# A change to a kernel

A Trainium2 kernel in Tile. Each change is traced through the code before it is run; then its result is given, and at the end why.

## The inputs

From the reference program:

~~~python
D_MODEL = 1024
BATCH = 1
SEQ = 1024
DEPTH = 1
GM_WIDTH = 1024
GM_GROUPS = 8
GM_GROUP_DIM = GM_WIDTH // GM_GROUPS
GM_CHUNK = 128
MLA_HEADS = 16
MLA_NOPE = 64
MLA_ROPE = 32
MLA_V = 64
MLA_Q_LORA = 384
MLA_KV_LORA = 256
ROPE_THETA = 10000.0
Q_BLOCK = 128
MEM_LEN = 256
MEM_HEADS = 4
MEM_HEAD_DIM = D_MODEL // MEM_HEADS
N_GROUPS = 8
EXPERTS_PER_GROUP = 8
N_EXPERTS = N_GROUPS * EXPERTS_PER_GROUP
TOP_K = 2
D_EXPERT = 256
MOE_BLOCK = 128
DEEPNORM_ALPHA = (2 * DEPTH) ** 0.25
DEEPNORM_BETA = (8 * DEPTH) ** -0.25
LN_EPS = 1e-5
RMS_EPS = 1e-6
MAX_POS_OFFSET = 2048
IN_SPLITS = (
    GM_WIDTH,
    2 * GM_WIDTH,
    2 * GM_WIDTH + MLA_Q_LORA,
    2 * GM_WIDTH + MLA_Q_LORA + MLA_KV_LORA,
    2 * GM_WIDTH + MLA_Q_LORA + MLA_KV_LORA + MLA_ROPE,
    2 * GM_WIDTH + MLA_Q_LORA + MLA_KV_LORA + MLA_ROPE + D_MODEL,
)
IN_COLS = IN_SPLITS[-1] + D_MODEL
kernel_name = "hybrid_gmlp_mla_memxattn_hmoe_deepnorm"
_first_inputs = setup_inputs
~~~

The reference program's inputs, by name, type and shape:

~~~text
x: float32 [1, 1024, 1024]
mem: float32 [1, 256, 1024]
positions: int32 [1, 1024]
w_in: float32 [1, 1024, 4768]
b_in: float32 [1, 4768]
gm_ln_g: float32 [1, 1024]
gm_ln_b: float32 [1, 1024]
gm_w_s: float32 [1, 8, 128, 128]
gm_b_s: float32 [1, 8, 128]
w_gm_out: float32 [1, 1024, 1024]
mla_q_norm_g: float32 [1, 384]
mla_kv_norm_g: float32 [1, 256]
w_uq: float32 [1, 384, 1536]
w_uk: float32 [1, 256, 1024]
w_uv: float32 [1, 256, 1024]
w_mla_out: float32 [1, 1024, 1024]
w_o: float32 [1, 1024, 1024]
ln1_g: float32 [1, 1024]
ln1_b: float32 [1, 1024]
w_mq: float32 [1, 1024, 1024]
w_mk: float32 [1, 1024, 1024]
w_mv: float32 [1, 1024, 1024]
w_mo: float32 [1, 1024, 1024]
ln2_g: float32 [1, 1024]
ln2_b: float32 [1, 1024]
w_group_router: float32 [1, 1024, 8]
b_group_router: float32 [1, 8]
w_expert_router: float32 [1, 1024, 64]
b_expert_router: float32 [1, 64]
w_exp_gate: float32 [1, 64, 1024, 256]
w_exp_up: float32 [1, 64, 1024, 256]
w_exp_down: float32 [1, 64, 256, 1024]
ln3_g: float32 [1, 1024]
ln3_b: float32 [1, 1024]
~~~

## The kernel

This version passes the check below. Parts that the changes do not touch are left out, as marked.

~~~python
import math
import contextlib
from contextlib import ExitStack
import numpy as np
import concourse.bacc as _bacc
import concourse.bass as bass
import concourse.tile as tile
from concourse import mybir
from concourse.bass_utils import run_bass_kernel_spmd
from concourse.masks import make_identity
F32 = mybir.dt.float32
FR = mybir.dt.float32r
I32 = mybir.dt.int32
# ... lines 14 to 16 left out
AX = mybir.AxisListType
PSUM = bass.MemoryType.PSUM
DRAM = bass.MemoryType.DRAM
# ... lines 20 to 24 left out
NP = NE // 2
# ... lines 26 to 37 left out
class Act:
    def __init__(self, pool, name, n=8, quad=False):
        pools = pool if isinstance(pool, list) else [pool]
        self.t = [pools[j % len(pools)].tile([128, 2048], FR, name=f"{name}{j}", tag="act") for j in range(n)]
# ... lines 42 to 54 left out
class K:
# ... lines 56 to 65 left out
    def pool(self, name, bufs=1, space=None, side=None):
# ... lines 67 to 85 left out
    def load_w(self, src, n, split=True):
# ... lines 87 to 89 left out
        w = self.wp.tile([128, 2, 1024], FR, name="wsp", tag="wsp")
        self.split(w[:, 0, :n], w[:, 1, :n], raw[:, :n])
        return w
    def mm3(self, out, ah, al, bh, bl, start, stop):
        mm = self.nc.tensor.matmul
        mm(out, ah, bh, start=start, stop=False)
        mm(out, ah, bl, start=False, stop=False)
        mm(out, al, bh, start=False, stop=stop)
# ... lines 98 to 137 left out
    def router_consts(self):
        nc, p = self.nc, self.cp
        ts = nc.vector.tensor_scalar
# ... lines 141 to 144 left out
        self.i8 = iota(8, "i8", -8)
# ... lines 146 to 152 left out
        self.up = p.tile([128, 128], FR, name="up")
        ts(self.up, jp, 0.0, None, op0=ALU.is_gt)
        self.ends = p.tile([NP, NP], FR, name="ends")
        ts(self.ends, jp[:NP, :NP], 0.0, None, op0=ALU.is_ge)
        self.ones = p.tile([128, 128], FR, name="ones")
        ts(self.ones, jp, 0.0, 1.0, op0=ALU.mult, op1=ALU.add)
# ... lines 159 to 162 left out
    def natural(self, ps, t, x, w, kts=range(8), nk=8):
# ... lines 164 to 169 left out
    def latents(self, xT, fill):
        nc = self.nc
        with ExitStack() as px:
# ... lines 173 to 229 left out
            def kr_extra(pt, sl):
# ... lines 231 to 237 left out
                self.split(kr[:64, 0].bitcast(FR), kr[:64, 1], t1)
# ... lines 239 to 288 left out
    def rope_tables(self):
        nc = self.nc
        pos_i = self.gp.tile([128, 1024], F32, name="pos_i", tag="g").bitcast(I32)
# ... lines 292 to 308 left out
    def proj_t(self, pss, w, nk, x):
        mm = self.nc.tensor.matmul
        hs = slice(0, 512), slice(512, 1024)
        for kt in range(nk):
            wh, wl = w(kt)
            st, sp = kt == 0, kt == nk - 1
            for h, ps in zip(hs, pss):
                mm(ps, wh, x.at(0, kt, h), start=st, stop=False)
            for h, ps in zip(hs, pss):
                mm(ps, wh, x.at(1, kt, h), start=False, stop=False)
            for h, ps in zip(hs, pss):
                mm(ps, wl, x.at(0, kt, h), start=False, stop=sp)
    def mla_proj(self, filler):
        nc = self.nc
        with ExitStack() as px:
# ... lines 324 to 329 left out
            def stage(pp):
                st = sp.tile([128, 2, 1024], FR, name="st", tag="st")
# ... lines 332 to 341 left out
            for j in range(4):
# ... lines 343 to 351 left out
                st = sp.tile([128, 2, 1024], FR, name="st", tag="st")
# ... lines 353 to 361 left out
            for g in range(2):
                w = self.load_w(self.i["w_vv"][g], 1024)
                for t in range(8):
# ... lines 365 to 368 left out
                    self.split(vt[:, :, 64:128].bitcast(FR), vt[:, :, 0:64], p3)
# ... lines 370 to 375 left out
    def mla_pools(self, px):
# ... lines 377 to 383 left out
        self.mk = mk = one.tile([128, 256], F32, name="mk")
        nc.gpsimd.memset(mk, 0.0)
        nc.gpsimd.affine_select(out=mk, in_=mk, pattern=[[1, 256]], compare_op=ALU.is_ge, fill=-BIG,
                                base=-128, channel_multiplier=-1)
        self.kts, self.vts, self.qts = [], [], []
        for b in range(3):
            kt = one.tile([97, 2, 1024], FR, name=f"kT{b}")
# ... lines 391 to 393 left out
            vt = one.tile([128, 8, 129], FR, name=f"vT{b}")
            nc.gpsimd.memset(vt[:, :, 128:129].bitcast(F32), 1.0)
            self.vts.append(vt)
            self.qts.append(one.tile([97, 2, 1024], FR, name=f"qT{b}"))
    def mla(self):
# ... lines 399 to 401 left out
        with ExitStack() as px:
            mtile = self.bank
            sm = self.mla_sm
            H = {}
# ... lines 406 to 417 left out
            def maxima(h, qb):
# ... lines 419 to 428 left out
                if c0:
                    nc.vector.tensor_reduce(out=pm[:, qb, 2:3], in_=p0, op=ALU.max, axis=AX.X)
# ... lines 431 to 434 left out
                if d:
                    nc.vector.tensor_reduce(out=pm[:, qb, 1:2], in_=p1[:, :d], op=ALU.max, axis=AX.X)
                if qb == 7:
                    mx = H[h]["mx"] = sm.tile([128, 8], F32, name="mx")
                    nc.vector.tensor_reduce(out=mx, in_=pm, op=ALU.max, axis=AX.X)
            def max_row(h):
# ... lines 441 to 443 left out
                mr = sm.tile([8, 128], FR, name="mr")
# ... lines 445 to 449 left out
            def scores(h, kb):
# ... lines 451 to 461 left out
                nc.vector.tensor_tensor(s[:, q0:q0 + dg], s[:, q0:q0 + dg], self.mk[:, 256 - dg:], op=ALU.add)
                e = ep.tile([128, 1024], F32, name="pe", tag="e")
                nc.scalar.activation(e[:, q0:], s[:, q0:], AF.Exp, scale=MLA_SCALE)
                pq = pp.tile([128, 2, 1024], FR, name="pq", tag="p")
                nc.scalar.activation(pq[:, 0, q0:], e[:, q0:], AF.Copy)
                H[h, kb] = (e, pq)
            def low(h, kb):
# ... lines 469 to 472 left out
            def values(h, kb):
                vt, pq = H[h]["v"], H.pop((h, kb))[1]
                if kb == 0:
                    H[h]["o"] = ps_o.tile([128, 1024], F32, name="po")
                    H[h]["ot"] = op.tile([65, 1024], F32, name="ot")
                po, ot = H[h]["o"], H[h]["ot"]
                for a, b in chunks(kb)[1]:
                    nc.tensor.matmul(po[0:65, a:b], vt[:, kb, 64:129], pq[:, 0, a:b], start=kb == 0, stop=False)
                    nc.tensor.matmul(po[0:64, a:b], vt[:, kb, 0:64], pq[:, 0, a:b], start=False, stop=False)
                    nc.tensor.matmul(po[0:65, a:b], vt[:, kb, 64:129], pq[:, 1, a:b], start=False,
                                     stop=kb == (3 if a < 512 else 4))
                if kb == 3:
                    nc.scalar.activation(ot[:, :512], po[:65, :512], AF.Copy)
                if kb == 4:
                    nc.scalar.activation(ot[:, 512:], po[:65, 512:], AF.Copy)
# ... lines 488 to 507 left out
            with tc.manual_schedule(engines={ET.PE, ET.Activation, ET.DVE, ET.Pool}):
                for i in range(-AHEAD, N):
# ... lines 510 to 513 left out
                    def put_low(at):
                        if lows == at and 0 <= i + 1 < N:
                            h, n = divmod(i + 1, 8)
                            low(h, KO[n])
# ... lines 518 to 547 left out
    def mem_kv(self, between):
        nc = self.nc
        mt = [self.pb.tile([128, 2048], FR, name=f"memT{j}", tag="act").rearrange("p (k n) -> p k n", k=8) for j in range(2)]
        for k in range(2):
            self.split(mt[0][:, 4 * k:4 * k + 4], mt[1][:, 4 * k:4 * k + 4], self.memr[:, k])
        for f in range(8):
# ... lines 554 to 558 left out
            self.split(st[:, 0].bitcast(FR), st[:, 1], ps[:, :256])
# ... lines 560 to 562 left out
        for sl in range(2):
            wts = [self.load_w(self.i["w_mv"][sl, kk], 1024) for kk in range(4)]
            for m in range(2):
# ... lines 566 to 570 left out
                self.split(st[:, 0].bitcast(FR), st[:, 1], ps)
                self.unit()
                self.defer(1, lambda m=m, sl=sl, st=st: nc.sync.dma_start(self.mv_d[m, :, :, sl * 512:(sl + 1) * 512], st))
    def gmlp(self, half):
        nc = self.nc
        one, sm = self.g1, self.gsm
        if half == 0:
# ... lines 578 to 582 left out
            self.wsT = one.tile([128, 2, 1024], FR, name="wsT")
# ... lines 584 to 593 left out
        vs = self.g1.tile([128, 2, 4, 1024], FR, name="vs", tag="vs")
# ... lines 595 to 628 left out
    def load_a(self, aT):
        for f in range(8):
            a = self.gp.tile([128, 1024], F32, name="al", tag="g")
# ... lines 632 to 676 left out
    def out_ln(self, aT, wname, res, gname, bname, dst, xT, loads=lambda: None):
        nc = self.nc
        with ExitStack() as px:
# ... lines 680 to 686 left out
            for sl in range(2):
# ... lines 688 to 692 left out
                for t in range(8):
                    ts = slice(t * 128, (t + 1) * 128)
# ... lines 695 to 715 left out
                    def turn(t=t, ts=ts, x=x):
                        nc.sync.dma_start(dst[t], x)
                        for q in range(2):
# ... lines 719 to 723 left out
                            self.last = self.split(xT.four(0, q, ts), xT.four(1, q, ts), p3)
                    self.defer(2, turn)
    def clear_y(self, pool):
# ... lines 727 to 729 left out
        for f in range(8):
            self.nc.sync.dma_start(y[f], z[:, None, :].to_broadcast([128, 8, 256]))
            yield
    def mem_attn(self, xT, qT, oT):
# ... lines 734 to 749 left out
        with ExitStack() as px:
# ... lines 751 to 753 left out
            def scores(h, half):
                if half == 0:
                    mk = kvp.tile([128, 2, 2, 256], FR, name="mk", tag="mk")
                    for f in range(2):
                        nc.sync.dma_start(mk[:, f].bitcast(F32), self.mk_d[2 * h + f])
                    mv = self.wp.tile([128, 2, 1024], FR, name="mv", tag="wsp")[:, 0].rearrange("p (m a n) -> p m a n", m=2, a=2)
                    for m in range(2):
                        nc.sync.dma_start(mv[:, m].bitcast(F32), self.mv_d[m][:, :, h * 256:(h + 1) * 256])
                    kv[h] = mk, mv
                mk, mv = kv[h]
                e4 = self.gp.tile([128, 1024], F32, name="e4", tag="g").rearrange("p (c n) -> p c n", c=4)
                for c2 in range(2):
                    ps = self.bank().rearrange("p (c n) -> p c n", c=2)
                    for c in range(2):
                        t = 4 * half + 2 * c2 + c
                        ts = slice(t * 128, (t + 1) * 128)
                        for f in range(2):
                            self.mm3(ps[:, c], qT.at(0, 2 * h + f, ts), qT.at(1, 2 * h + f, ts), mk[:, f, 0], mk[:, f, 1],
                                     f == 0, f == 1)
                    nm = sm.tile([128, 2], F32, name="nm")
                    nc.vector.tensor_reduce(out=nm, in_=ps, op=ALU.max, axis=AX.X)
# ... lines 775 to 784 left out
            def turn(e4):
                pT = self.wp.tile([128, 2, 1024], FR, name="pT", tag="wsp").rearrange("p m (a n) -> p m a n", a=2)
                for m in range(2):
                    pt = self.bank()
                    for c in range(4):
                        nc.tensor.transpose(pt[:, c * 128:(c + 1) * 128], e4[:, c, m * 128:(m + 1) * 128], self.ident)
                    self.split(pT[:, m, 0], pT[:, m, 1], pt)
                return pT
            def values(h, half, pT):
                mv = kv[h][1]
                for d in range(2):
                    po = self.bank()
                    dsl = slice(d * 128, (d + 1) * 128)
                    for m in range(2):
                        self.mm3(po, mv[:, m, 0, dsl], mv[:, m, 1, dsl], pT[:, m, 0], pT[:, m, 1], m == 0, m == 1)
                    hs = slice(half * 512, (half + 1) * 512)
                    self.split(oT.at(0, 2 * h + d, hs), oT.at(1, 2 * h + d, hs), po)
            E, P = {}, {}
            clear = self.clear_y(kvp)
            for i in range(10):
                if i < 8:
                    E[i] = scores(*divmod(i, 2))
                    next(clear)
                if i >= 2:
                    values(*divmod(i - 2, 2), P.pop(i - 2))
                if 1 <= i < 9:
                    P[i - 1] = turn(E.pop(i - 1))
    def logits_load(self):
        self.wr = self.load_w(self.i["w_r"], 576)
    def logits(self, x2T, t0, n):
        nc, wr = self.nc, self.wr
        ps = self.bank()
        m = n * 128
        hs = slice(t0 * 128, t0 * 128 + m)
        for kt in range(8):
            ks = slice(kt * 72, (kt + 1) * 72)
            self.mm3(ps[:72, :m], wr[:, 0, ks], wr[:, 1, ks], x2T.at(0, kt, hs), x2T.at(1, kt, hs), kt == 0, kt == 7)
        self.unit()
        lt = self.gp.tile([128, 1024], F32, name="lt", tag="g")
        self.last = nc.scalar.activation(lt[:72, :m], ps[:72, :m], AF.Identity, bias=self.rb)
        yield
        pl = self.bank()[:, :72 * n].rearrange("p (c n) -> p c n", c=n)
        for c in range(n):
            nc.tensor.transpose(pl[:, c], lt[:72, c * 128:(c + 1) * 128], self.ident[:72, :72])
        nc.vector.tensor_copy(self.L[:, t0:t0 + n], pl)
    def router_tiles(self, px):
# ... lines 831 to 846 stand in the diff
        stt, g, mm = nc.vector.scalar_tensor_tensor, nc.gpsimd, nc.tensor.matmul
        hs = slice(t0, t0 + nt)
        L = self.L[:, hs]
        n = [0]
        def t4(*d):
            n[0] += 1
            return p.tile([128, nt, *d], F32, name=f"rh{t0}_{n[0]}")
        def bc(c, d):
            return c[:, :, None].to_broadcast([128, nt, d])
        b8 = self.i8[:, None, :].to_broadcast([128, nt, 8])
        def first_max(v, j):
            m, at, c = self.mx[:, j, hs], t4(), t4(8)
            tr(out=m, in_=v, op=ALU.max, axis=AX.X)
            yield
            if nt > 2:
                tt(c, v, bc(m, 8), op=ALU.is_ge)
                yield
                tt(c, c, b8, op=ALU.mult)
            else:
                for t in range(nt):
                    stt(c[:, t], v[:, t], m[:, t:t + 1], self.i8, op0=ALU.is_ge, op1=ALU.mult)
            yield
            tr(out=at, in_=c, op=ALU.min, axis=AX.X)
            return at
        ga = yield from first_max(L[:, :, 0:8], 0)
        yield
        hi, gb, ipg = t4(), t4(), t4(NP)
        g.tensor_scalar(hi, ga, -4.0, None, op0=ALU.is_ge)
        g.tensor_scalar(ipg[:, :, 0], hi, float(NP), None, op0=ALU.mult)
        g.tensor_scalar(gb, ga, -8.0, None, op0=ALU.mult)
        g.tensor_tensor(gb, gb, ipg[:, :, 0], op=ALU.add)
        g.tensor_tensor(ipg, self.ip[:, None, :].to_broadcast([128, nt, NP]), bc(gb, NP), op=ALU.add)
        g.tensor_scalar(self.side[:, hs], hi, -2.0, 1.0, op0=ALU.mult, op1=ALU.add)
        pe = self.pe[:, hs]
        if nt > 2:
            o = t4(8)
            tt(o, b8, bc(ga, 8), op=ALU.is_equal)
            yield
            tt(pe.rearrange("p t (g j) -> p t g j", g=8), L[:, :, 8:72].rearrange("p t (g j) -> p t g j", g=8),
               o[:, :, :, None].to_broadcast([128, nt, 8, 8]), op=ALU.mult)
        else:
            for t in range(nt):
                stt(pe[:, t], self.g8, ga[:, t:t + 1], L[:, t, 8:72], op0=ALU.is_equal, op1=ALU.mult)
        yield
        es = t4(8)
        tr(out=es, in_=pe.rearrange("p t (g j) -> p t j g", g=8), op=ALU.add, axis=AX.X)
        yield
        for k in range(2):
            at = yield from first_max(es, 1 + k)
            yield
            if k == 0:
                o = t4(8)
                tt(o, b8, bc(at, 8), op=ALU.is_equal)
                yield
                stt(es, o, -BIG, es, op0=ALU.mult, op1=ALU.add)
            tt(self.oh[:, k, hs], ipg, bc(at, NP), op=ALU.is_equal)
            if k == 0:
                pp = self.bank_g()[:, :nt * NP].rearrange("p (t e) -> p t e", t=nt)
                for t in range(t0):
                    mm(pp, self.ones, self.M[:, t][:, None, :].to_broadcast([128, nt, NP]), start=t == 0, stop=False)
            yield
            g.tensor_tensor(self.V0[:, k, hs], self.oh[:, k, hs], bc(self.idv[:, 8 * k + t0:8 * k + t0 + nt], NP), op=ALU.mult)
        tt(self.M[:, hs], self.oh[:, 0, hs], self.oh[:, 1, hs], op=ALU.add)
        yield
        mm(pp, self.up, self.M[:, hs], start=t0 == 0, stop=False)
        for t in range(nt - 1):
            mm(pp[:, t + 1:], self.ones, self.M[:, t0 + t][:, None, :].to_broadcast([128, nt - 1 - t, NP]), start=False,
               stop=t == nt - 2)
        for k in range(2):
            tt(self.tmp[:, k, hs], self.oh[:, k, hs], pp, op=ALU.mult)
        yield
        for k in range(2):
            tr(out=self.rk[:, k, hs], in_=self.tmp[:, k, hs], op=ALU.add, axis=AX.X)
        yield
        for t in range(t0, t0 + nt, 2):
            for k in range(2):
                self.rank_onehot(k, t)
                for u in range(2):
                    mm(self.pv, self.R[k][t // 2][:, u], self.V0[:, k, t + u], start=k + t + u == 0, stop=k + t + u == 8)
                yield
# ... lines 927 to 934 stand in the diff
        ts(g, ps, -1024.0, -1024.0, op0=ALU.is_ge, op1=ALU.mult)
        self.indexed = self.nc.vector.scalar_tensor_tensor(gi, ps, 2048.0, g, op0=ALU.add, op1=ALU.add)
# ... lines 937 to 944 stand in the diff
    def router_weights(self, t0, nt):
        nc, p = self.nc, self.rp
        tt, stt = nc.vector.tensor_tensor, nc.vector.scalar_tensor_tensor
        hs = slice(t0, t0 + nt)
        gd, gs, ex = (p.tile([128, nt, n], F32, name=f"{c}{t0}") for c, n in (("gd", 8), ("gs", 1), ("ex", 1)))
        gs, ex = gs[:, :, 0], ex[:, :, 0]
        tt(gd, self.L[:, hs, 0:8], self.mx[:, 0, hs, None].to_broadcast([128, nt, 8]), op=ALU.subtract)
        tt(ex, self.mx[:, 2, hs], self.mx[:, 1, hs], op=ALU.subtract)
        nc.scalar.activation(gd, gd, AF.Exp)
        nc.scalar.activation(ex, ex, AF.Exp)
        yield
        nc.vector.tensor_reduce(out=gs, in_=gd, op=ALU.add, axis=AX.X)
        yield
        stt(gs, ex, 1.0, gs, op0=ALU.add, op1=ALU.mult)
        yield
        nc.vector.reciprocal(gs, gs)
        yield
        w = self.w
        tt(w[:, 0, hs], gs, self.side[:, hs], op=ALU.mult)
        yield
        tt(w[:, 1, hs], w[:, 0, hs], ex, op=ALU.mult)
        for k in range(2):
            tt(self.wt[:, k, hs], self.oh[:, k, hs], w[:, k, hs, None].to_broadcast([128, nt, NP]), op=ALU.mult)
        yield
        for k in range(2):
            self.split(self.W[k][:, hs, 0], self.W[k][:, hs, 1], self.wt[:, k, hs])
    def warm(self, n):
        R = self.R[0][0].rearrange("p t n -> p (t n)")
        p = self.eps_y.tile([128, 1024], F32, name="py", tag="py")
        for j in range(n):
            self.nc.tensor.matmul(p[:, :256], self.ones, R, start=True, stop=True)
    def router_masks(self):
        pw = self.bank_o()[:, :2 * NP]
        for n in range(16):
            if n == 8:
                yield
            t, k = divmod(n, 2)
            self.nc.tensor.matmul(pw, self.R[k][t // 2][:, t % 2], self.W[k][:, t].rearrange("p a n -> p (a n)"), start=n == 0, stop=n == 15)
# ... lines 983 to 1014 stand in the diff
        fl, sl, jj, ge = (p.tile([128, 2, 8], F32, name=n) for n in ("fl", "sl", "jj", "ge"))
        g.tensor_scalar(fl, self.rk, 128.0, None, op0=ALU.is_ge)
        for m in range(2, 8):
            g.tensor_scalar(ge, self.rk, 128.0 * m, None, op0=ALU.is_ge)
# ... lines 1019 to 1066 stand in the diff
        R = self.ep.tile([128, 2, 1024], FR, name="R", tag="ex", bufs=1).rearrange("p k (j t n) -> p k j t n", j=4, t=2)
        self.R = [[R[:, k, j] for j in range(4)] for k in range(2)]
        self.W = [self.ep.tile([128, 2, 256], FR, name=f"W{k}", tag="ehs").rearrange("p a n -> p (a n)").rearrange("p (t a n) -> p t a n", t=8, a=2)
                  for k in range(2)]
        one = px.enter_context(self.pool("exg"))
        self.xg = [one.tile([128, 1024], F32, name=f"xg{b}") for b in range(3)]
        self.ey = [one.tile([128, 1024], F32, name="ey")]
    def more_rows(self):
        big = self.rx.tile([128, 2048], FR, name="xys", tag="act").bitcast(F32)
        self.nc.gpsimd.memset(big[:, :1024], 0.0)
        self.xg.append(big[:, :1024])
        self.ey.append(big[:, 1024:])
    def expert_psum(self, px):
        self.eps_x = px.enter_context(self.pool("epx", 1, PSUM))
        self.eps_g = px.enter_context(self.pool("epg", 2, PSUM))
        self.eps_h = px.enter_context(self.pool("eph", 1, PSUM))
        self.eps_y = px.enter_context(self.pool("epy", 1, PSUM))
        self.eps_o = px.enter_context(self.pool("epo", 1, PSUM))
    def wload(self, src, pool):
        raw = pool.tile([128, 2048], FR, name="raw", tag="act").bitcast(F32)
        if len(src.shape) == 3:
            self.nc.sync.dma_start(raw.rearrange("p (k n) -> p k n", k=2), src)
        else:
            for c in self.halves(len(self.raws)):
                d = self.nc.sync.dma_start(raw[:, c], src[:, c])
        if self.behind is not None:
            self.tc.add_manual_dep(d.ins, self.behind.ins.name, mybir.DependencyInfo(mybir.DependencyClass.Sync, mybir.DependencyReason.DATA), reason="behind smaller transfers")
        return raw
    def gather(self, n, idx):
        xg = self.xg[n % 4]
        self.nc.gpsimd.indirect_dma_start(out=xg, out_offset=None, in_=self.x2_d.rearrange("t p d -> (t p) d"),
                                          in_offset=bass.IndirectOffsetOnAxis(ap=idx, axis=0),
                                          bounds_check=1023, oob_is_err=False)
        return xg
    def scatter(self, n, y, idx):
        s = self.nc.gpsimd.indirect_dma_start(out=self.y_d, out_offset=bass.IndirectOffsetOnAxis(ap=idx, axis=0),
                                          in_=y, in_offset=None, bounds_check=2047, oob_is_err=False)
        if 0 < n < NP - 1:
            self.tc.declare_no_dep(s.ins, self.scattered.ins, reason="rows of another pair")
        self.scattered = s
    def turn_x(self, xg, n=1):
        px = self.eps_x.tile([128, 1024], F32, name="px", tag="px")
        x = self.ep.tile([128, 2, 1024], FR, name="ex", tag="ex", bufs=1)
        for f in range(8):
            self.nc.tensor.transpose(px[:, f * 128:(f + 1) * 128], xg[:, f * 128:(f + 1) * 128], self.ident)
# ... lines 1112 to 1115 left out
    def gate_up(self, pg, x, w, c):
        for k in range(4):
            sl = slice(k * 512, (k + 1) * 512)
            xs = slice((4 * c + k) * 128, (4 * c + k + 1) * 128)
            self.mm3(pg, x[:, 0, xs], x[:, 1, xs], w[0][:, sl], w[1][:, sl], 4 * c + k == 0, 4 * c + k == 7)
    def bank_g(self):
        return self.eps_g.tile([128, 512], F32, name="pg", tag="pg")
    def bank_o(self):
        return self.eps_o.tile([128, 512], F32, name="pov", tag="pov")
    def hidden(self, pg, mask):
        nc = self.nc
        h = self.ep.tile([128, 256], F32, name="eh", tag="eh")
        nc.scalar.activation(h, pg[:, :256], AF.Silu)
        nc.vector.scalar_tensor_tensor(h, pg[:, 256:], mask, h, op0=ALU.mult, op1=ALU.mult)
        return h
    def turn_h(self, h):
# ... lines 1132 to 1134 left out
        hs = self.ep.tile([128, 2, 256], FR, name="ehs", tag="ehs")
# ... lines 1136 to 1144 left out
    def pair(self, n, xs, w, mask, sidx, xg, al, ahead, between=lambda: None, first=lambda: None):
        nc = self.nc
        h = []
        for b in range(2):
            pg = self.bank_g()
            for c in range(2):
# ... lines 1151 to 1157 left out
                self.gate_up(pg, xs, w(2 * b + c), c)
            h.append(self.hidden(pg, mask[:, b]))
# ... lines 1160 to 1165 left out
        py = self.eps_y.tile([128, 1024], F32, name="py", tag="py")
# ... lines 1167 to 1173 left out
        def store():
            y = self.ey[(n + 1) % 2] if n < NP else xg
            for c in (slice(0, 1024),) if n != NP - 1 else (slice(0, 512), slice(512, 1024)):
                nc.vector.scalar_tensor_tensor(y[:, c], xg[:, c], al, py[:, c], op0=ALU.mult, op1=ALU.add)
# ... lines 1178 to 1189 left out
        self.slots, self.holds = 7 * [self.pb], {}
# ... lines 1191 to 1197 left out
    def high(self, n):
        if n < min(len(self.src), 6 * NP):
            w = [self.pa[0].tile([128, 2048], FR, name="wh", tag="act")]
            for c in self.halves(n):
                self.nc.scalar.activation(w[0][:, c], self.raws[n][:, c], AF.Copy)
            self.ws[n] = w
    def low(self, n, eng, load=True):
        if n < min(len(self.src), 6 * NP):
            w = self.ws[n]
            w.append(self.pa[1].tile([128, 2048], FR, name="wl", tag="act"))
            for c in self.halves(n):
                eng.tensor_tensor(w[1][:, c], self.raws[n][:, c], w[0][:, c].bitcast(F32), op=ALU.subtract)
            if load:
                self.load(self.room(n))
    def room(self, n):
        return n + 12 - (n >= 7)
    def gathers(self):
        gi = self.main[0]
        return {i: self.gather(i, gi[:, i:i + 1]) for i in range(3)}
    def experts(self, rest, xg):
        nc, tc = self.nc, self.tc
        gi, si, al = self.main
        xs = {}
        xs[0] = self.turn_x(xg[0], 2)
        mask = self.main_mask
        ready = 0
        order = contextlib.ExitStack()
        ET = mybir.EngineType
        order.enter_context(tc.manual_schedule(engines={ET.PE, ET.Activation, ET.DVE, ET.Pool}))
        for i in range(NP):
            def ahead():
                nonlocal ready
                slow = lambda m: m % 6 == 5 and m < 6 * NP - 6
                m = ready + 2
                self.high(m + 1)
                if slow(m + 1):
                    self.low(m + 1, nc.gpsimd, False)
                if ready and not slow(m):
                    self.low(m, nc.vector)
                elif ready:
                    self.load(self.room(m))
                ready += 1
            def between():
                if i + 1 < NP:
                    xs[i + 1] = self.turn_x(xg[i + 1])
            def first():
                if 1 <= i and i + 3 < NP:
                    xg[i + 3] = self.gather(i + 3, gi[:, i + 3:i + 4])
# ... lines 1246 to 1252 stand in the diff
                next(over, None)
            if i == 20:
                rest.close()
                lgb = self.final_loads(self.ctx)
# ... lines 1257 to 1263 stand in the diff
                self.flush()
                self.post()
                self.src += [self.y_d.rearrange("(k t p) d -> t p k d", k=2, t=8)[t] for t in range(8)]
                self.load(self.room(ready + 1))
            self.pair(i, xs.pop(i), lambda c: self.ws[6 * i + c], mask[:, :, i:i + 1],
                      si[:, i:i + 1] if i < NP - 1 else None, xg[i], al[:, i:i + 1], ahead, between, first)
        self.flush()
        self.post()
        self.final()
        order.close()
        tc.no_sync_barrier()
        with tc.If(self.nb > 0):
            self.overflow()
    def select(self, idx):
        g = self.nc.gpsimd
        f = self.fin.tile([128, 1], F32, name="tok", bufs=1)
        self.sel = self.fin.tile([128, 1024], FR, name="sel", bufs=1)
        g.tensor_copy(f, idx)
        for t in range(8):
            g.tensor_scalar(self.sel[:, t * 128:(t + 1) * 128], self.i128, f, -128.0 * t, op0=ALU.subtract, op1=ALU.is_equal)
            yield
# ... lines 1285 to 1300 stand in the diff
                nc.vector.tensor_copy(oa, al[:, bass.ds(j, 1)])
                one = lambda a: a.rearrange("o p n -> (o p) n") if len(a.shape) == 3 else a.rearrange("o p c n -> (o p) c n")
                src = self.wparts(*(one(q[bass.ds(e + d, 1)]) for q in (gu, wd) for d in (0, NP)))
                self.src, self.raws, self.ws = src, [self.wload(q, self.pb) for q in src], {}
                xg = self.gather(0, og)
                x = self.turn_x(xg)
                n = iter(range(6))
                def ahead():
                    c = next(n, None)
                    if c is not None:
                        self.high(c)
                        self.low(c, nc.vector)
                ahead()
                self.pair(NP, x, lambda c: self.ws[c], om, os_, xg, oa, ahead)
                self.flush()
                self.post()
        self.scatter(NP - 1, self.ey[0], self.main[1][:, NP - 1:])
        self.final(False)
    def final_loads(self, px):
        nc = self.nc
        self.lgb = px.enter_context(self.pool("lgb", side="right")).tile([128, 2, 1024], F32, name="lgb")
        self.fin = px.enter_context(self.pool("fins", 8, side="right"))
        one = self.fin.tile([1, 128], F32, name="one", bufs=1)
        nc.gpsimd.memset(one, 1.0)
        for j, n in enumerate(("ln3_g", "ln3_b")):
            row = self.fin.tile([1, 1024], F32, name="row", bufs=1)
            nc.sync.dma_start(row, self.i[n])
            yield
            for q in range(2):
                c = slice(q * 512, (q + 1) * 512)
                pg = self.bank_g()
                nc.tensor.matmul(pg, one, row[:, c], start=True, stop=True)
                nc.scalar.activation(self.lgb[:, j, c], pg, AF.Copy)
    def final(self, first=True):
        nc, mm = self.nc, self.nc.tensor.matmul
        stt = nc.vector.scalar_tensor_tensor
        lg, lb = self.lgb[:, 0], self.lgb[:, 1]
        sm = self.fin
        halves = [slice(q * 512, (q + 1) * 512) for q in range(2)]
        nc.scalar.activation(sm.tile([128, 1], F32, name="fs"), self.i128[:, :1], AF.Sqrt)
        if first:
            y2 = self.ep.tile([128, 2, 1024], FR, name="ex", tag="ex", bufs=1)
            yl = self.ey[0]
            for c in halves:
                self.split(y2[:, 0, c], y2[:, 1, c], yl[:, c])
        def row_sum(t):
            if first:
                y = self.raws[6 * NP + t].rearrange("p (k n) -> p k n", k=2)
            else:
                y = self.pa[t % 2].tile([128, 2048], FR, name="fy", tag="act").bitcast(F32).rearrange("p (k n) -> p k n", k=2)
# ... lines 1351 to 1354 left out
            if first:
                for c in halves:
                    mm(ps[:, c], self.ident, y[:, 1, c], start=True, stop=False)
                    for j in range(2):
                        mm(ps[:, c], self.sel[:, t * 128:(t + 1) * 128], y2[:, j, c], start=False, stop=j == 1)
# ... lines 1360 to 1386 left out
def build(nc, tc, ctx, ins, out, upto=99):
# ... lines 1388 to 1412 left out
    with ExitStack() as dense:
# ... lines 1414 to 1444 left out
                        k.proj_in_t(xT, 9)
                        k.proj_in_t(xT, 10)
                        for j in range(4):
                            st(2 * j)
                            k.proj_in_t(xT, 11 + j)
                            st(2 * j + 1)
                        k.proj_in_t(xT, 15)
                        st = k.gmlp(1)
                        k.proj_in_t(xT, 16)
                        k.proj_in_t(xT, 17)
                        for j in range(4):
                            st(2 * j)
                            k.proj_in_t(xT, 18 + j)
                            st(2 * j + 1)
                        k.proj_in_t(xT, 22)
                        k.flush()
                    w = k.load_w(k.i["w_t"][23], 1024)
                    aT = Act(front.enter_context(k.pool("aT", 8, side="right")), "aT")
                    k.load_a(aT)
                    k.proj_in_t(xT, 23, w)
                    k.flush()
                k.mem_load(late)
                k.mla_pools(mla)
                heads = k.mla()
                k.gate_gm(aT, heads)
                k.flush()
                front.close()
                next(heads, None)
                mla.close()
                if upto < 3:
                    return k
                k.psp = dense.enter_context(k.pool("psd2", 8, PSUM))
                k.pb = ctx.enter_context(k.pool("bigB", 8, side="right"))
                k.mem_kv(k.load_o)
        k.pa = [ctx.enter_context(k.pool(f"bigA{j}", 4, side="right")) for j in range(2)]
        mg = Act(k.pa, "mg")
        k.merge(k.oT, mg)
        x1T = Act(k.pb, "x1T", quad=True)
        k.out_ln(mg, "w_o", k.i["x"], "ln1_g", "ln1_b", k.x1_d, x1T)
        qT = Act(k.pa, "qT")
        o2 = Act(k.pb, "o2", quad=True)
        k.mem_attn(x1T, qT, o2)
        x2T = Act(k.pa, "x2T", quad=True)
        k.out_ln(o2, "w_mo", k.x1_d, "ln2_g", "ln2_b", k.x2_d, x2T, k.logits_load)
# ... lines 1489 to 1496 stand in the diff
        lg = [k.logits(x2T, *q) for q in ((0, 4), (4, 2), (6, 2))]
        next(lg[0])
        k.flush()
        k.holds = {n: k.normed for n in range(8)}
        k.load(7)
        if 4 == 4: next(lg[0], None)
        next(lg[1])
        if 4 == 6: next(lg[0], None)
        next(lg[1], None)
        next(lg[2])
        parts = [k.router_part(0, 4), k.router_part(4, 8 - 4)]
        for _ in range(9):
            next(parts[0])
        next(lg[2], None)
    k.expert_pools(ctx)
    k.expert_psum(ctx)
    ring = 8 * [k.pb] + 2 * [k.rx]
    k.slots = ring[:7] + [k.pa[1]] + ring[7:] + 20 * ring
    k.load(HOLD)
    k.pv = k.eps_h.tile([128, 256], F32, name="ph", tag="ph")[:, :NP]
    wts = [k.router_weights(0, 4), k.router_weights(4, 8 - 4)]
    n = 0
    while parts:
        n += 1
        for q in list(parts):
            if next(q, 0) == 0:
                parts.remove(q)
        if len(parts) == 1 and 1:
            next(wts[0], None)
        if n == 4:
            for t in k.xg:
# ... lines 1528 to 1534 stand in the diff
        for q in list(wts):
            if next(q, 0) == 0:
                wts.remove(q)
    m = k.router_masks()
    next(m)
    k.warm(6)
    next(m, None)
    k.warm(16)
    k.high(2)
    for n in range(2):
        k.low(n, nc.vector)
    k.low(2, nc.gpsimd)
    order.close()
    k.experts(rest, xg)
    return k
def layout(a):
    c = np.ascontiguousarray
    w_in = np.asarray(a["w_in"])[0]
    b_in = np.asarray(a["b_in"])[0]
    x = np.asarray(a["x"])[0]
    def g(n):
        return np.asarray(a[n])[0]
    def nat(w, per, n):
        kt = w.shape[0] // 128
        v = w.reshape(kt, 128, -1)
        gr = [v[i:i + per] for i in range(0, kt, per)]
        res = np.zeros((len(gr), 128, per * v.shape[2]), w.dtype)
        for j, q in enumerate(gr):
            res[j, :, :q.shape[0] * v.shape[2]] = q.transpose(1, 0, 2).reshape(128, -1)
        return c(res)
    def nat2(w):
        return np.stack([nat(w[:, :512], 2, 512), nat(w[:, 512:], 2, 512)])
    def tr(w):
        kt, f = w.shape[0] // 128, w.shape[1] // 128
        return c(w.reshape(kt, 128, f, 128).transpose(2, 1, 0, 3).reshape(f, 128, kt * 128))
    kr = np.arange(2688, 2720)
    kvc = np.concatenate([np.arange(2432, 2688), kr[:16], kr[:16], kr[16:], kr[16:]])
    tcols = np.concatenate([np.arange(0, 1024), np.arange(2720, 4768)])
    w_v = w_in[:, 1024:2048]
    inv = np.float32(10000.0) ** (-(np.arange(16, dtype=np.float32)) / np.float32(16))
    rope_c = np.stack([np.tile(inv, 8), np.repeat(np.float32([-1.0, 1.0]), 64)], 1).astype(np.float32)
    w_uq = g("w_uq")
    hd = np.arange(16)[:, None] * 96
    qn = (hd + np.arange(64)).reshape(-1)
    qr = (hd.reshape(4, 1, 4, 1) + 64 + np.arange(2)[None, :, None, None] * 16 + np.arange(16)).reshape(-1)
# ... lines 1580 to 1619 left out
def program(arrays, upto=99):
    nc = _bacc.Bacc("TRN2", target_bir_lowering=False, num_devices=1)
    dts = {"float32": F32, "int32": I32}
# ... lines 1623 to 1632 left out
~~~

## The check

Each version is built for the chip and then run in the instruction-level simulator with its race detector on. The run must end, and the outputs must be finite and agree with the reference within bounds. A version can fail by a data race, a semaphore race, a deadlock, NaN or inf, wrong values, a read of memory that it has not written, or a refusal by the build. The simulator fills memory that was never written with NaN and refuses most reads of bytes that still belong to an earlier tile. Tile gives a tile its slot at its first write; tiles of one tag take their slots in the order in which the code first writes them, while other ready work may be reordered; a deadlock over slots is found when the kernel is built. The race detector takes semaphore waits and drains, with what follows from them, as order. Queue order serves between TensorE's matmuls and transposes, except in the row-tile case below; on another engine it does not order a compute instruction's write after an earlier compute instruction's read, whatever the distance. It also counts as data races, when nothing orders them, two engines on one PSUM bank and 32-partition quadrant, reads included; two matmuls from different row tiles of one tiling mode into one bank and quadrant; and two Pool instructions in which different Q7 cores both read or both write the same 16 partitions, the cores being counted from each operand's start partition. A wait on an engine's compute instruction covers its earlier compute instructions. Most reads of SBUF or PSUM bytes last written under another tensor's name are refused, padding included.

## Change 1, to the kernel above

~~~diff
--- before.py
+++ after.py
@@ -831,16 +831,15 @@
         nc, p = self.nc, px.enter_context(self.pool("rout", side="right"))
         self.rp = p
         self.side = p.tile([128, 8], F32, name="side")
-        self.oh = p.tile([128, 2, 8, NP], F32, name="oh")
+        self.oh = self.rt.tile([128, 2, 8, NP], F32, name="oh")
         self.V0 = p.tile([128, 2, 8, NP], FR, name="V")
         self.M = p.tile([128, 8, NP], FR, name="M")
         self.pe = p.tile([128, 8, 64], F32, name="pe")
         self.tmp = p.tile([128, 2, 8, NP], F32, name="tmp")
-        self.Ro = [p.tile([128, 2, 128], FR, name=f"Ro{j}") for j in range(2)]
-        self.w = p.tile([128, 2, 8], F32, name="w")
+        self.w = self.rt.tile([128, 2, 8], F32, name="w")
         self.wt = p.tile([128, 2, 8, NP], F32, name="wt")
         self.mx = p.tile([128, 3, 8], F32, name="mx3")
-        self.rk = p.tile([128, 2, 8], F32, name="rk")
+        self.rk = self.rt.tile([128, 2, 8], F32, name="rk")
     def router_part(self, t0, nt):
         nc, p = self.nc, self.rp
         tt, ts, tr = nc.vector.tensor_tensor, nc.vector.tensor_scalar, nc.vector.tensor_reduce
@@ -927,8 +926,8 @@
     def rank_onehot(self, k, t):
         self.nc.vector.tensor_tensor(self.R[k][t // 2], self.i128[:, None, :].to_broadcast([128, 2, 128]),
                                      self.rk[:, k, t:t + 2, None].to_broadcast([128, 2, 128]), op=ALU.is_equal)
-    def indices(self, ps, n, name):
-        p, rt, ts = self.rp, self.rt, self.nc.vector.tensor_scalar
+    def indices(self, p, rt, ps, n, name):
+        ts = self.nc.vector.tensor_scalar
         g = p.tile([128, n], F32, name=name + "g")
         gi, si = (rt.tile([128, n], I32, name=name + c) for c in ("gi", "si"))
         al = rt.tile([128, n], F32, name=name + "al")
@@ -937,8 +936,8 @@
         ts(si, ps, 2048.0, None, op0=ALU.add)
         ts(al, ps, -1024.0, ALPHA, op0=ALU.is_lt, op1=ALU.mult)
         return gi, si, al
-    def masks(self, pw, n, name):
-        mk = self.rt.tile([128, 2, n], F32, name=name + "m")
+    def masks(self, rt, pw, n, name):
+        mk = rt.tile([128, 2, n], F32, name=name + "m")
         self.nc.vector.tensor_scalar(mk[:, 0], pw, 0.0, None, op0=ALU.max)
         self.nc.vector.tensor_scalar(mk[:, 1], pw, -1.0, 0.0, op0=ALU.mult, op1=ALU.max)
         return mk
@@ -983,32 +982,36 @@
         pws = self.rp.tile([128, 2, NP], F32, name="pws")
         self.nc.vector.tensor_copy(pws, pw.rearrange("p (a n) -> p a n", a=2))
         self.nc.vector.tensor_tensor(pws[:, 0], pws[:, 0], pws[:, 1], op=ALU.add)
-        self.main_mask = self.masks(pws[:, 0], NP, "x")
-    def router_overflow(self):
-        nc, p = self.nc, self.rp
-        v, g = nc.vector, nc.gpsimd
-        mm = nc.tensor.matmul
+        self.main_mask = self.masks(self.rt, pws[:, 0], NP, "x")
+    def router_counts(self):
+        nc, p = self.nc, self.rt
+        v, mm = nc.vector, nc.tensor.matmul
         pc = self.bank_o()[:, :128]
         for t in range(8):
             mm(pc[:NP], self.M[:, t], self.ones, start=t == 0, stop=t == 7)
-        cn, ob, nb = (p.tile([NP, 1], F32, name=n) for n in ("cn", "ob", "nb"))
-        yield
-        v.tensor_copy(cn, pc[:NP, 0:1])
-        g.tensor_scalar(ob, cn, 128.0, None, op0=ALU.is_gt)
-        for m in range(2, 8):
-            g.tensor_scalar(nb, cn, 128.0 * m, None, op0=ALU.is_gt)
-            g.tensor_tensor(ob, ob, nb, op=ALU.add)
-        R = self.Ro
-        obb = R[0][:NP, 0]
-        self.V = self.V0.rearrange("p k t n -> p (k t n)")[:, :192].rearrange("p (a b n) -> p a b n", a=4, b=3)
-        g.tensor_copy(obb, ob.to_broadcast([NP, 128]))
+        cn, ob = (p.tile([NP, 1], F32, name=n) for n in ("cn", "ob"))
+        past = p.tile([NP, 8], F32, name="past")
+        yield
+        v.tensor_scalar(cn, pc[:NP, 0:1], -1024.0, None, op0=ALU.add)
+        v.tensor_scalar(past, self.i8[:NP], 128.0, cn, op0=ALU.mult, op1=ALU.is_lt)
+        v.tensor_reduce(out=ob, in_=past, op=ALU.add, axis=AX.X)
+        obb = p.tile([NP, 128], FR, name="obb")
+        v.tensor_scalar(ob, ob, -1.0, 0.0, op0=ALU.add, op1=ALU.max)
+        v.tensor_copy(obb, ob.to_broadcast([NP, 128]))
         yield
         po = self.bank_o()[:, :2 * NP].rearrange("p (a n) -> p a n", a=2)
         mm(po[:, 0], obb, self.up[:NP, :NP], start=True, stop=True)
         mm(po[:, 1], obb, self.ends, start=True, stop=True)
         yield
-        ose = p.tile([128, 2, NP], F32, name="ose")
-        v.tensor_copy(ose, po)
+        self.ose = p.tile([128, 2, NP], F32, name="ose")
+        v.tensor_copy(self.ose, po)
+        self.nbi = p.tile([128, 1], I32, name="nbi")
+        v.tensor_copy(self.nbi, self.ose[:, 1, NP - 1:NP])
+    def router_overflow(self, p):
+        nc = self.nc
+        v, g = nc.vector, nc.gpsimd
+        mm = nc.tensor.matmul
+        ose = self.ose
         pv2 = p.tile([128, 32], F32, name="pv2")
         W2 = p.tile([128, 2, 2, 8], FR, name="W2")
         self.split(W2[:, 0], W2[:, 1], self.w, g)
@@ -1019,48 +1022,49 @@
             g.tensor_tensor(fl, fl, ge, op=ALU.add)
         g.tensor_scalar(ge, fl, -128.0, None, op0=ALU.mult)
         g.tensor_tensor(sl, ge, self.rk, op=ALU.add)
+        big = self.pa[1].tile([128, 2048], FR, name="ovs", tag="act")
+        low = self.pa[1].tile([128, 2048], F32, name="ovl", tag="act")
+        tmp = low[:, :512].rearrange("p (k t n) -> p k t n", k=2, t=8)
         for k in range(2):
-            g.tensor_tensor(self.tmp[:, k], self.oh[:, k], ose[:, 0][:, None, :].to_broadcast([128, 8, NP]), op=ALU.mult)
-        yield
+            g.tensor_tensor(tmp[:, k], self.oh[:, k], ose[:, 0][:, None, :].to_broadcast([128, 8, NP]), op=ALU.mult)
         for k in range(2):
-            v.tensor_reduce(out=jj[:, k], in_=self.tmp[:, k], op=ALU.add, axis=AX.X)
+            v.tensor_reduce(out=jj[:, k], in_=tmp[:, k], op=ALU.add, axis=AX.X)
         g.tensor_tensor(jj, jj, fl, op=ALU.add)
         g.tensor_scalar(fl, fl, 1.0, None, op0=ALU.min)
         g.tensor_tensor(jj, jj, fl, op=ALU.mult)
         g.tensor_scalar(jj, jj, -1.0, None, op0=ALU.add)
+        R = [big[:, 512 + 256 * j:768 + 256 * j].rearrange("p (u n) -> p u n", u=2) for j in range(2)]
+        V4 = big[:, 1024:1216].rearrange("p (a b n) -> p a b n", a=4, b=3)
         for n in range(16):
             k, t = divmod(n, 8)
             g.tensor_scalar(R[n % 4 // 2][:, n % 2], self.i128, sl[:, k, t:t + 1], None, op0=ALU.is_equal)
-            V = self.V[:, n % 4]
+            V = V4[:, n % 4]
             g.tensor_scalar(V[:, 0], self.i16, jj[:, k, t:t + 1], self.idv[:, n:n + 1], op0=ALU.is_equal, op1=ALU.mult)
             for j in range(2):
                 g.tensor_scalar(V[:, 1 + j], self.i16, jj[:, k, t:t + 1], W2[:, j, k, t:t + 1].bitcast(F32),
                                 op0=ALU.is_equal, op1=ALU.mult)
             if n % 4 == 3:
-                yield
                 pg = self.bank_o()[:, :32]
                 for j in range(4):
-                    mm(pg[:, :16], R[j // 2][:, j % 2], self.V[:, j, 0], start=j == 0, stop=j == 3)
+                    mm(pg[:, :16], R[j // 2][:, j % 2], V4[:, j, 0], start=j == 0, stop=j == 3)
                 pw = pg[:, 16:]
                 for j in range(8):
-                    mm(pw, R[j // 4][:, j // 2 % 2], self.V[:, j // 2, 1 + j % 2], start=j == 0, stop=j == 7)
-                yield
+                    mm(pw, R[j // 4][:, j // 2 % 2], V4[:, j // 2, 1 + j % 2], start=j == 0, stop=j == 7)
                 if n == 3:
                     v.tensor_copy(pv2, pg)
                 else:
                     v.tensor_tensor(pv2, pv2, pg, op=ALU.add)
-        yield
-        self.over = self.indices(pv2[:, :16], 16, "o")
-        self.over_mask = self.masks(pv2[:, 16:], 16, "o")
-        eb = self.pe.rearrange("p t n -> p (t n)").rearrange("p (b e) -> p b e", b=16)
+        over = self.indices(p, p, pv2[:, :16], 16, "v")
+        mask = self.masks(p, pv2[:, 16:], 16, "v")
+        eb = low[:, 512:1024].rearrange("p (b e) -> p b e", b=16)
         v.tensor_tensor(eb, ose[:, 1][:, None, :].to_broadcast([128, 16, NP]),
                         self.i16[:, :, None].to_broadcast([128, 16, NP]), op=ALU.is_le)
-        ebf = p.tile([128, 17], F32, name="ebf")
-        v.tensor_reduce(out=ebf[:, 0:16], in_=eb, op=ALU.add, axis=AX.X)
-        g.tensor_scalar(ebf[:, 0:16], ebf[:, 0:16], NP - 1.0, None, op0=ALU.min)
-        g.tensor_copy(ebf[:, 16:17], ose[:, 1, NP - 1:NP])
-        self.obi = self.rt.tile([128, 17], I32, name="obi")
-        g.tensor_copy(self.obi, ebf)
+        ebf = p.tile([128, 16], F32, name="ebf")
+        v.tensor_reduce(out=ebf, in_=eb, op=ALU.add, axis=AX.X)
+        g.tensor_scalar(ebf, ebf, NP - 1.0, None, op0=ALU.min)
+        obi = p.tile([128, 16], I32, name="obi")
+        g.tensor_copy(obi, ebf)
+        return over, mask, obi
     def expert_pools(self, px):
         self.rx = px.enter_context(self.pool("rawx", 3))
         self.ep = px.enter_context(self.pool("ex", 2))
@@ -1246,7 +1250,7 @@
                 if i > 20:
                     next(sel, None)
             if i == 1:
-                over = self.router_overflow()
+                over = self.router_counts()
                 self.more_rows()
                 xg[3] = self.gather(3, gi[:, 3:4])
             if i >= 1:
@@ -1257,7 +1261,7 @@
                 next(lgb)
                 sel = self.select(gi[:, NP - 1:])
             if i == 24:
-                self.nb = nc.values_load(self.obi[0:1, 16:17], min_val=0, max_val=15)
+                self.nb = nc.values_load(self.nbi[0:1, 0:1], min_val=0, max_val=15)
             if i in (22, 24):
                 next(lgb, None)
             if i == NP - 1:
@@ -1285,16 +1289,15 @@
     def overflow(self):
         nc, tc = self.nc, self.tc
         gu, wd = self.i["w_gu"], self.i["w_dn"]
-        gi, si, al = self.over
-        mask = self.over_mask
         with ExitStack() as po:
             ix = po.enter_context(self.pool("ovi"))
+            (gi, si, al), mask, obi = self.router_overflow(ix)
             og = ix.tile([128, 1], I32, name="og")
             os_ = ix.tile([128, 1], I32, name="os")
             om = ix.tile([128, 2, 1], F32, name="om")
             oa = ix.tile([128, 1], F32, name="oa")
             with tc.For_i(0, self.nb, 1) as j:
-                e = nc.values_load(self.obi[0:1, bass.ds(j, 1)], min_val=0, max_val=NP - 1)
+                e = nc.values_load(obi[0:1, bass.ds(j, 1)], min_val=0, max_val=NP - 1)
                 nc.vector.tensor_copy(og, gi[:, bass.ds(j, 1)])
                 nc.vector.tensor_copy(os_, si[:, bass.ds(j, 1)])
                 nc.vector.tensor_copy(om, mask[:, :, bass.ds(j, 1)])
@@ -1489,8 +1492,8 @@
         k.weights.close()
         k.first_weights()
         k.rt = ctx.enter_context(k.pool("rt", side="right"))
-        k.L = k.rt.tile([128, 8, 72], F32, name="L")
         k.router_tiles(rest)
+        k.L = k.rp.tile([128, 8, 72], F32, name="L")
         order = contextlib.ExitStack()
         ET = mybir.EngineType
         order.enter_context(tc.manual_schedule(engines={ET.PE, ET.Activation, ET.DVE, ET.Pool}))
@@ -1528,7 +1531,7 @@
                 nc.gpsimd.memset(t, 0.0)
             for j in range(2):
                 k.high(j)
-    k.main = k.indices(k.pv, NP, "x")
+    k.main = k.indices(k.rp, k.rt, k.pv, NP, "x")
     k.holds = {HOLD: k.indexed}
     xg = k.gathers()
     while wts:
~~~

### Trace

1. The diff, in its order:
   - `router_tiles`: `oh`, `w` and `rk` move from `rout` to `rt`, and `Ro` goes.
   - `indices`/`masks`: the pools become arguments.
   - `router_masks`: passes `self.rt`.
   - `router_counts`: new first half, with `cn`, `ob`, `past`, `obb`, `ose`, `nbi` in `rt`, the PSUM bank from `bank_o`, and the count arithmetic on Vector.
   - `router_overflow(p)`: no longer a generator. Its scratch is `ovs`/`ovl`, tag `act` of `pa[1]`, and it returns its results.
   - `experts`: calls `router_counts` at `i == 1` and loads `nb` from `nbi` at `i == 24`.
   - `overflow`: runs `router_overflow(ix)` inside `tc.If`.
   - `build`: `L` moves from `rt` to `rout`, after `router_tiles`. `k.main` passes `k.rp, k.rt`.

2. Pool lifetimes. Does anything in `rout` outlive `rest.close()` at `i == 20`? The deferred code reads `self.oh`, `self.w`, `self.rk`, `self.ose`, all now in `rt`, entered on `ctx`. `tmp`, `pe`, `V0` and `Ro` are no longer read there: `tmp` is a view of `ovl`, `eb` is `low[:, 512:1024]`, and `V4` and `R` are views of `ovs`. `M` is read only in the first part of `router_counts`, at `i == 1`. `L` is last read by `router_part` and `router_weights`, both drained by `while parts` and `while wts`. No read of `rout` bytes remains after its close.

3. Is each moved tile created before use? `k.rt` is entered, then `router_tiles(rest)` uses `self.rt`, then `k.L = k.rp.tile(...)`, then `logits`, whose copy writes `self.L[:, t0:t0 + n]`. The three ranges (0,4), (4,2), (6,2) cover all 8 tiles under the new tensor. This order closes.

4. The count arithmetic. `i8` comes from `iota(8, "i8", -8)`, so -8..-1. This fits `ga` compared with -4 for group 4. `cn` = count - 1024, and `past[m]` is 128·(m-8) < count - 1024, so count > 128m for m = 0..7. The sum is ceil(count/128). Then `-1` and max 0:
   - count 0 gives 0-1, so 0.
   - count 128 gives 1-1 = 0.
   - count 129 gives 2-1 = 1.
   - count 1024 gives 8-1 = 7.
   The former code counted m = 1..7 with count > 128m: 0, 0, 1, 7. The values agree and are exact in fp32.

5. Legality. `v.tensor_scalar(cn, pc[:NP, 0:1], ...)` is Vector reading PSUM, one input. `past` takes an immediate and a `[NP,1]` fp32 pointer, and all operands start at partition 0. `obb` is FR, `[NP,128]`, written by Vector and read as stationary operand with K = 32, M = 128, so `po` has all 128 partitions. `nbi` is `[128,1]` from `ose[:, 1, 31:32]`, the inclusive cumulative total, which is what `ebf[:, 16:17]` carried. The Trainium skill's vector page says a same-engine read-after-write is unsafe without a semaphore. `cn`→`past`→`ob`→`obb` are tile accesses, and Tile tracks RAW on them and emits the waits.

6. Schedule of the generator. The hunk's `next(over, None)` runs for `i >= 1`: trip 1 issues eight matmuls into `pc`, trip 2 reads `pc` and writes `obb`, trip 3 writes `po`, trip 4 copies `ose` and `nbi`. Could the one-slot `pov` tag deadlock under manual order? `pc` is last read in trip 2 before `po` is first written in trip 3. `po` is last read in trip 4. The next `pov` tile comes later in code, so each engine's written order frees the slot before its next writer. `nbi` is written about 20 trips before `values_load` at `i == 24`.

7. Deferred part, scratch shapes. `tmp` = 2·8·32 = 512 floats, `low[:, :512]`. `eb` = 16·32 = 512, `low[:, 512:1024]`. `R[0]` is `big[:, 512:768]`, `R[1]` is `768:1024`, and `V4` is `1024:1216` = 192 = 4·3·16. There are no overlaps. Both tiles are 8192 bytes per partition, as the other `act` tiles.

8. Slots of `pa[1]`: four. `ovl` is first written by `tmp`, `ovs` by the `R` write, so the first writes stand in the reverse order of `tile()`. Slots are given at first write, and four suffice. Earlier `wl` tiles and one raw tile have had their last readers by the end of `experts`. `ovl` ends at `ebf` and `ovs` at the n = 15 matmuls, before the loop's `self.low` takes slots. No cycle appears.

9. The 16-trip loop by hand. n = 0..3 write `R[0][:,0]`, `R[0][:,1]`, `R[1][:,0]`, `R[1][:,1]` and `V4[:,0..3]` completely. At n = 3 the matmuls read `R[j//2][:, j%2]` with `V4[:, j, 0]`, then the eight weight matmuls read `R[j//4][:, j//2%2]`. n = 4 rewrites `R[0]` on Pool while PE may still read: a WAR on one tile, which Tile orders. The second group's `start` clears the bank's bits after the first group has finished, and the Trainium skill's PSUM page says data stay. `pv2` is copied at n = 3 and added at 7, 11, 15. Every byte read has been written.

10. Pool instructions. All operands start at partition 0 over 128 partitions, so each Q7 core keeps its own 16 partitions. `jj` passes between Vector and Pool under Tile's waits.

11. Results inside the `If`. `indices(p, p, ..., "v")` gives `vg`, `vgi`, `vsi`, `val`; `masks` gives `vm`. None clashes with `og`, `os`, `om`, `oa`, `pv2`, `fl`, `sl`, `jj`, `ge`. `obi` has 16 columns and `j < nb`, at most 15. It is written before the loop, and the register loads read it as a tile. `indices` also sets `self.indexed`, which the hold for the earlier load no longer needs.

12. Constants. `i16`, `idv`, `i128` are read later than before. `router_consts` takes `p = self.cp`, but the lines creating `i16` and `idv` are left out. `i128` is already read after `i == 20` by `select`.

13. Space. `rt` loses `L` (2304) and gains `oh` 2048, `w` and `rk` 128, `obb` 512, `ose` 256 and small ones, less about 400 of old overflow results: a few hundred bytes net. `ovi` grows by about 1 KB. `rout` shrinks by over 2 KB. The total with every pool open cannot be formed, since pools are left out. A tight fit remains the unseen risk.

14. Weighing. No fault was met. The riskiest new access is the `If` body reading `oh`, `rk` and `w` long after `rest` closes; `self.rt.tile(...)` on a `ctx` pool closes it. The residual risk is a build refusal for space. The forecast is a pass.

Verdict before the run: it passes the check (chance of passing: 80 in 100).

### Result

The version passed the check. It also gave the right result on a Trainium2 chip.

## Why change 1 passed

A near version deadlocked:

~~~text
DeadlockException: Deadlock detected!
Tile om_17082 (needed by I-17112, InstTensorCopy from kernel.py::1302) is waiting for a slot of tag 'om' (without tag= or offset=, a tile's tag is its name) of pool 'ovi' (bufs=1); all of that tag's slots are held by om_17071.
If the tiles on a line above must be live at the same time, raise bufs= for their tag or give some of them another tag.
  line 1632, in kernel: nc, _ = program(arrays)
  line 1627, in program: with tile.TileContext(nc, schedule_with_timeline_sim=True) as tc, ExitStack() as ctx:
~~~

From that version to this one:

~~~diff
--- before.py
+++ after.py
@@ -1024,5 +1024,6 @@
         g.tensor_tensor(sl, ge, self.rk, op=ALU.add)
         big = self.pa[1].tile([128, 2048], FR, name="ovs", tag="act")
-        tmp = big[:, :512].bitcast(F32).rearrange("p (k t n) -> p k t n", k=2, t=8)
+        low = self.pa[1].tile([128, 2048], F32, name="ovl", tag="act")
+        tmp = low[:, :512].rearrange("p (k t n) -> p k t n", k=2, t=8)
         for k in range(2):
             g.tensor_tensor(tmp[:, k], self.oh[:, k], ose[:, 0][:, None, :].to_broadcast([128, 8, NP]), op=ALU.mult)
@@ -1054,7 +1055,7 @@
                 else:
                     v.tensor_tensor(pv2, pv2, pg, op=ALU.add)
-        over = self.indices(p, p, pv2[:, :16], 16, "o")
-        mask = self.masks(p, pv2[:, 16:], 16, "o")
-        eb = big[:, 1536:].bitcast(F32).rearrange("p (b e) -> p b e", b=16)
+        over = self.indices(p, p, pv2[:, :16], 16, "v")
+        mask = self.masks(p, pv2[:, 16:], 16, "v")
+        eb = low[:, 512:1024].rearrange("p (b e) -> p b e", b=16)
         v.tensor_tensor(eb, ose[:, 1][:, None, :].to_broadcast([128, 16, NP]),
                         self.i16[:, :, None].to_broadcast([128, 16, NP]), op=ALU.is_le)
~~~

The place most exposed is the pool `ovi` (bufs=1), which now holds both the results of `router_overflow(ix)` and the loop's tiles `og`, `os`, `om`, `oa`. None of them has `tag=`, so each tile's tag is its name, as the message states, and equal names share one slot.

The near version called `masks(p, pv2[:, 16:], 16, "o")`, and `name + "m"` gave `om`. That tile, likely om_17071, is still needed by `nc.vector.tensor_copy(om, mask[:, :, bass.ds(j, 1)])`, while the copy's destination, likely om_17082, asks for the same slot. The read that would release the slot belongs to the very instruction waiting for it, so the build found a deadlock.

Here the name is "v", so the mask is `vm` and the results are `vgi`, `vsi`, `val`; each has its own slot. `name + "g"` had also given `og`, but that scratch is dead after `indices`, so it could be released and the message does not name it.

In the kernel before the change these results lay in `rt` and the scratch `og` in `rout`, apart from `ovi`, and the name "o" was harmless there.

The counts, the `ovs`/`ovl` views and the moves to `rt` hold as well.

The trace in hindsight. Step 11 decided it: `vg`, `vgi`, `vsi`, `val`, `vm` against `og`, `os`, `om`, `oa` is the comparison that separates this version from the deadlocked one. Step 14 nevertheless names another access as the riskiest, the reads of `oh`, `rk` and `w` in the `If`.

One false statement: step 2, "`M` is read only in the first part of `router_counts`"; `router_part` reads it too, though before `rest` closes, so nothing changes. The recounted totals stand: about 300 bytes net in `rt`, 1024 added in `ovi`.

Step 4's values of `i8`, step 12's constants and step 13's total rest on left-out lines. The pass settles the space doubt and the lifetimes in `rout`.

To carry over. When scratch and results move into a pool with bufs=1 whose tiles have no `tag=`, spell out every name, including those built by concatenation, and compare them with the names already there. An equal name deadlocks when the earlier tile is still read by the instruction that first writes the later one.
